# A change to a kernel

A Trainium2 kernel in raw Bass. Each change is traced through the code before it is run; then its result is given, and at the end why.

## The inputs

From the reference program:

~~~python
D_MODEL = 2048
BATCH = 1
SEQ = 256
DEPTH = 1
DEC_BATCH = 1
DEC_SEQ = 64
PAST_LEN = 256
CHUNK = 64
Q_BLOCK = 128
ATT_HEADS = 8
ATT_HD = 64
ATT_WIDTH = ATT_HEADS * 2 * ATT_HD
ROPE_DIM = ATT_HD // 4
ROPE_THETA = 500000.0
SSM_WIDTH = D_MODEL - ATT_WIDTH
SSM_P = 16
SSM_GROUPS = SSM_WIDTH // SSM_P
SSM_N = 64
DT_MIN = 0.001
DT_MAX = 0.1
IN_WIDTH = 3 * ATT_WIDTH + SSM_WIDTH
PEER_HEADS = 8
PEER_KEYS = 128
PEER_EXPERTS = PEER_KEYS * PEER_KEYS
PEER_QDIM = 256
PEER_HALF = PEER_QDIM // 2
PEER_TOPK = 16
PEER_BLOCK = 128
EPS = 1e-6
NEG_INF = -1e30
kernel_name = 'hymba_diffattn_s5_peer_stream_step'
~~~

The reference program's inputs, by name, type and shape:

~~~text
x_prompt: float32 [1, 256, 2048]
x_sample: float32 [1, 64, 2048]
cache_k: float32 [1, 1, 256, 8, 2, 64]
cache_v: float32 [1, 1, 256, 8, 128]
state_ssm_re: float32 [1, 1, 64, 64]
state_ssm_im: float32 [1, 1, 64, 64]
norm1_g: float32 [1, 2048]
w_in: float32 [1, 2048, 4096]
q_norm_g: float32 [1, 64]
k_norm_g: float32 [1, 64]
lambda_q1: float32 [1, 64]
lambda_k1: float32 [1, 64]
lambda_q2: float32 [1, 64]
lambda_k2: float32 [1, 64]
subln_g: float32 [1, 128]
ssm_a_re: float32 [1, 64, 64]
ssm_a_im: float32 [1, 64, 64]
ssm_log_dt: float32 [1, 64]
ssm_b_re: float32 [1, 64, 64, 16]
ssm_b_im: float32 [1, 64, 64, 16]
ssm_c_re: float32 [1, 64, 16, 64]
ssm_c_im: float32 [1, 64, 16, 64]
ssm_d: float32 [1, 1024]
w_glu: float32 [1, 1024, 1024]
b_glu: float32 [1, 1024]
w_out: float32 [1, 2048, 2048]
norm2_g: float32 [1, 2048]
w_peer_q: float32 [1, 2048, 2048]
peer_keys: float32 [1, 8, 2, 128, 128]
peer_u: float32 [1, 16384, 2048]
peer_v: float32 [1, 16384, 2048]
~~~

## The kernel

This version passes the check below. Parts that the changes do not touch are left out, as marked.

~~~python
import math
import numpy as np
import concourse.bass as bass
from concourse import mybir
from contextlib import ExitStack
F32 = mybir.dt.float32
F32R = mybir.dt.float32r
BF16 = mybir.dt.bfloat16
U32 = mybir.dt.uint32
I32 = mybir.dt.int32
ALU = mybir.AluOpType
ACT = mybir.ActivationFunctionType
AX = mybir.AxisListType
P = 128
D = 2048
T_PROMPT, T_SAMPLE = 256, 64
T = T_PROMPT + T_SAMPLE
TILES = [(0, 128), (128, 128), (256, 64)]
NT = len(TILES)
DC = D // P
COLS = 512
BLOCK = 2048
HEADS, HD = 8, 64
PAST = 256
SSM_P, GROUPS, SSM_N = 16, 64, 64
GP = GROUPS // 2
STEP = 8
CH_PROMPT, CH_SAMPLE = T_PROMPT // STEP, T_SAMPLE // STEP
CH = CH_PROMPT + CH_SAMPLE
SEG = CH_SAMPLE
SEGS = CH // SEG
PH, PK, TOPK = 8, 128, 16
# ... lines 33 to 35 left out
SLOTS = 4
SECS = [48, 48, 32]
SECTIONS = len(SECS)
SEC_AT = [sum(SECS[:s]) for s in range(SECTIONS)]
# ... lines 40 to 46 stand in the diff
B_IN, B_GLU = 0, N_IN
# ... lines 48 to 58 stand in the diff
        return ctx.enter_context(nc.sbuf_tensor(name, shape, dt))
    def sem(name):
        return ctx.enter_context(nc.semaphore(name))
    with ctx:
        ARENA = 43590
        ring = sb("ring", [P, SLOTS, BLOCK])
        ident = sb("ident", [P, P])
        iota = sb("iota", [P, PK])[:, :]
        with ExitStack() as front:
            arena = front.enter_context(nc.sbuf_tensor("arena", [P, ARENA], F32))
            small = front.enter_context(nc.sbuf_tensor("small", [P, 960], F32))
        with ExitStack() as front:
            xT = front.enter_context(nc.sbuf_tensor("xT", [P, DC, T], F32))[:, :, :]
# ... lines 72 to 81 stand in the diff
            n = math.prod(dims)
            used[0] += n
# ... lines 84 to 86 left out
        def at(word, *dims):
            n = math.prod(dims)
            assert word + n <= ARENA, (word, dims)
            r = arena[:, word:word + n]
            if len(dims) == 2:
                return r.rearrange("p (a b) -> p a b", a=dims[0])
            if len(dims) == 3:
                return r.rearrange("p (a b c) -> p a b c", a=dims[0], b=dims[1])
            return r
# ... lines 96 to 122 left out
        CA = [at(29696, GP, 128), at(25600, GP, 128)]
        tmp_ca = [at(33792, GP, 128), at(37888, GP, 128)]
        k7 = at(42016, 1024)
        Tm = at(33792, STEP, 1024)
        mask = at(43040, 2, 256)
        dmask = at(43552, 16)
        qkT = at(0, 16, T)
        ckT, cv = at(5120, HEADS, PAST), at(7168, 2, 1024)
        sm = [at(9216, 2, T), at(9856, 2, T), at(28672, 2, T)]
        wT = at(10496, 2, 3, 128)
        o_tok = at(11264, NT, 1024)
# ... lines 134 to 148 left out
        Y = at(17408, STEP * 1024)
# ... lines 150 to 153 left out
        xn2 = at(6144, NT, D)
# ... lines 155 to 160 left out
        base = 24576
# ... lines 162 to 167 left out
        gs = at(base + 2368, PH)
        gate, pick_i, pick_j = at(base + 2376, NT, 128), at(base + 2760, NT, 128), at(base + 3144, NT, 128)
# ... lines 170 to 187 stand in the diff
            t0 = LOW_AT[n] if p else TILES[n][0]
            return xd[:, 4 * j:4 * j + 4, t0:t0 + TILES[n][1]]
# ... lines 190 to 193 left out
        def bank(b, n=COLS):
            return psum[:, b, 0:n]
        names = """consts x0 x1 x2 ssq var std xn tr1 xT x1_hi x1_lo mask ca dk
            slot0 slot1 slot2 slot3 in_mm in_out in_fold u_saved s5in
            lam_e lam s5dt s5exp s5sin s5w k7mm k7out k7st tz v_out k_out
            hvar hstd qk_ready qk_tr qkT  xg cache s_mm s_sm s_mx s_exp w_ready w_tr wT wT_part pv o_out
# ... lines 200 to 206 stand in the diff
                self.eng, self.sem, self.n = eng, S[name], 0
            def add(self, ins):
                self.n += 1
                ins.then_inc(self.sem, 1)
# ... lines 211 to 225 left out
        @block.sync
# ... lines 227 to 240 stand in the diff
            sp.wait_ge(S["in_fold"], 2)
            for n, (t0, r) in enumerate(TILES):
                sp.dma_start(io["u_tmp"][t0:t0 + r, :], proj[0:r, 0, n, :]).then_inc(S["u_saved"], 16)
# ... lines 244 to 265 left out
            for half in range(2):
                cc = slice(512 * half, 512 * (half + 1))
# ... lines 268 to 277 left out
            for n, (t0, r) in enumerate(TILES):
                sp.dma_start(x2[0:r, n, :], io["x"][t0:t0 + r, :]).then_inc(S["x_re"], 16)
            sp.dma_start(keys, io["keys"]).then_inc(S["keys"], 16)
            with sp.Fori(0, N_OUT // SLOTS) as i:
                turn("w_out", 0, B_OUT, i)
            turn("w_pq", 0, B_PQ, 0)
# ... lines 284 to 304 stand in the diff
            for dst, src in S5IN:
                pool.dma_start(dst, src).then_inc(S["s5in"], 16)
            def low_parts(first, end):
                with pool.Fori(first // SLOTS, end // SLOTS) as i:
                    for k in range(SLOTS):
                        for q in range(4):
                            pool.wait_ge(S["w_hi"], i * (4 * SLOTS) + (4 * k + q + 1))
                            pool.tensor_tensor(w_parts[:, q, 1, :], ring[:, k, 512 * q:512 * (q + 1)], w_parts[:, q, 0, :].bitcast(F32),
                                               ALU.subtract).then_inc(S["w_lo"], 1)
# ... lines 314 to 345 left out
            pool.wait_ge(S["dk"], 2)
# ... lines 347 to 353 stand in the diff
                act.dma_start(dst, src).then_inc(S["consts"], 16)
            for n, (t0, r) in enumerate(TILES):
                act.wait_ge(S[f"x{n}"], 16)
                act.activation(sq_full[0:r, :], x_tok[0:r, n, :], ACT.Square, accum_out=ssq[0:r, n:n + 1]).then_inc(S["ssq"], 1)
# ... lines 358 to 361 left out
            def high_rows(j, part, ready, hi_s, src=None):
                for n, (t0, r) in enumerate(TILES):
                    m = NT * j + n
                    act.wait_ge(S[ready], m + 1)
                    rows = bank(4 + m % 4).rearrange("p (a b) -> p a b", a=4)[:, :, 0:r] if src is None else src[:, 4 * j:4 * j + 4, t0:t0 + r]
# ... lines 367 to 374 left out
            def high(i, b, turn=SLOTS):
                k = b % SLOTS
                act.wait_ge(S[f"slot{k}"], i * (16 * turn // SLOTS) + 16 * (b // SLOTS + 1))
                for q in range(4):
                    if not (isinstance(i, int) and i == b == 0):
                        act.wait_ge(S["w_used"], i * (4 * turn) + (4 * b + q - 3))
                    act.activation(w_parts[:, q, 0, :], ring[:, k, 512 * q:512 * (q + 1)], ACT.Copy).then_inc(S["w_hi"], 1)
# ... lines 382 to 392 left out
            def evac_in(i, c2):
                for n, (t0, r) in enumerate(TILES):
                    dst = proj[0:r, bass.ds(i, 1), n, c2 * COLS:(c2 + 1) * COLS].rearrange("p o n -> p (o n)")
# ... lines 396 to 441 left out
            for u in range(NT * HEADS):
                n, h = divmod(u, HEADS)
                r, kk = TILES[n][1], keys_of[n]
                for c in range(2):
                    act.wait_ge(S["s_mx"], u + 1)
                    act.activation(sm[u % 3][0:r, c, 0:kk], sm[u % 3][0:r, c, 0:kk], ACT.Exp,
                                   bias=nb[0:r, u % 2, c:c + 1], scale=HD ** -0.5,
                                   accum_out=z[0:r, u % 2, c:c + 1]).then_inc(S["s_exp"], 1)
# ... lines 450 to 467 left out
            for q in range(16):
                act.wait_ge(S["y_mm"], q + 1)
                dst = Y[0:CH, :].rearrange("p (j g n) -> p g j n", j=STEP, g=GROUPS)
# ... lines 471 to 491 left out
            for n, (t0, r) in enumerate(TILES):
                act.wait_ge(S["out_x"], 9 + n + 1)
                act.activation(xn2[0:r, n, :], x2[0:r, n, :], ACT.Square, accum_out=ssq[0:r, n:n + 1]).then_inc(S["ssq2"], 1)
# ... lines 495 to 499 left out
            def queries_out(c):
                act.wait_ge(S["w_used"], 4 * B_PQ + 16 * (c + 1))
# ... lines 502 to 507 stand in the diff
            for b in range(4, N_PQ):
                high(0, B_PQ + b)
                if b % 4 == 0:
                    queries_out(b // 4 - 1)
                if b > 4 and b % 4 == 1:
# ... lines 513 to 522 stand in the diff
                    act.wait_ge(S[f"gw{tb % 2}"], 16 * (tb // 2))
                act.wait_ge(S["gs_mm"], m + 1)
                stage = g_stage[tb % 2].rearrange("p (i t) -> p i t", t=GT)[:, :, 4 * part:4 * part + 4]
                act.activation(stage, bank(2 + m % 3).rearrange("p (t i) -> p i t", t=4), ACT.Copy).then_inc(S["gs_out"], 1)
                if part == GT // 4 - 1:
                    act.wait_ge(S["gs_out"], m + 1)
                    act.dma_start(io["g_tmp"][:, :, tb, :].rearrange("c p x -> p c x"),
                                  g_stage[tb % 2].rearrange("p (c x) -> p c x", c=GCH)).then_inc(S[f"gw{tb % 2}"], 16)
            def gates_in(c):
                if c >= 2:
                    act.wait_ge(S["e_w"], GI * (c - 1))
# ... lines 534 to 582 stand in the diff
            def tt(out, a, b, op):
                return dve.tensor_tensor(out, a, b, op)
            def var_of(dst, src, n):
                return dve.tensor_scalar(dst, src, 1.0 / n, EPS, ALU.mult, ALU.add)
            def norm_rows(src, dst, ssq_s, var_s, std_s, xn_s):
                for n, (t0, r) in enumerate(TILES):
                    dve.wait_ge(S[ssq_s], n + 1)
                    var_of(var[0:r, n:n + 1], ssq[0:r, n:n + 1], D).then_inc(S[var_s], 1)
# ... lines 591 to 604 left out
            def low_rows(j, parts, hi_s, lo_s, src=None):
                for n, (t0, r) in enumerate(TILES):
                    m = NT * j + n
                    rows = (bank(4 + m % 4).rearrange("p (a b) -> p a b", a=4)[:, :, 0:r] if src is None
# ... lines 609 to 626 left out
            mag, half, full = sm_[0], sm_[1], sm_[2]
# ... lines 628 to 847 left out
            for c in range(2):
                for n, (t0, r) in enumerate(TILES):
                    dve.wait_ge(S["glu_mm"], 3 * c + n + 1)
                    cc = slice(c * COLS, (c + 1) * COLS)
# ... lines 852 to 864 left out
            for c in range(4):
                for n, (t0, r) in enumerate(TILES):
                    dve.wait_ge(S["out_mm"], 3 * c + n + 1)
                    xx = x2[0:r, n, c * COLS:(c + 1) * COLS]
# ... lines 869 to 887 left out
            for c in range(4):
                for n, (t0, r) in enumerate(TILES):
                    dve.wait_ge(S["sc_out"], NT * c + n + 1)
                    at_c = slice(HC * n + 4 * c, HC * n + 4 * c + 4)
# ... lines 892 to 898 stand in the diff
                chain(tt(cand[0:r].rearrange("p h (a b) -> p h a b", a=TOPK), spread(s4[:, :, 0, :].unsqueeze(3), *four),
# ... lines 900 to 902 left out
                tt(gate[0:r, n, :].rearrange("p (h k) -> p h k", h=PH), fv[0:r], spread(fv[0:r, :, 0:1], r, PH, TOPK),
                   ALU.subtract).then_inc(S["gmx"], 1)
# ... lines 905 to 907 left out
                for c, (pu, pf, pick) in enumerate(((pa_u, pa, pick_i), (pb_u, pb, pick_j))):
                    flat = pf[0:r].rearrange("p h k -> p (h k)")
                    chain(dve.tensor_copy(flat, pu[0:r]))
                    chain(tt(eq_k[0:r], spread(iota[0:r, 0:TOPK].unsqueeze(1), r, PH * TOPK, TOPK),
                             spread(flat.unsqueeze(2), r, PH * TOPK, TOPK), ALU.is_equal))
# ... lines 913 to 935 stand in the diff
                    dve.wait_ge(S["gs_mm"], 2 * (e - 1))
                if e:
                    dve.wait_ge(S["one"], 2 * e)
                tt(eqA, all_keys, ii, ALU.is_equal).then_inc(S["eqa"], 1)
# ... lines 940 to 993 stand in the diff
                for n, (t0, r) in enumerate(TILES):
# ... lines 995 to 1047 left out
                            pe.sem_inc(S["w_used"], 1)
# ... lines 1049 to 1187 left out
            def product(out, q, column, moving, start, stop):
                c = slice(column, column + 128)
                pe.matmul(out, w_parts[:, q, 0, c], moving(0), start=start, stop=False)
                pe.matmul(out, w_parts[:, q, 0, c], moving(1), start=False, stop=False)
                return pe.matmul(out, w_parts[:, q, 1, c], moving(0), start=False, stop=stop)
# ... lines 1193 to 1216 left out
            def spread_gates(m):
                pe.wait_ge(S["one"], 2 * (m // 2 + 1))
                if m >= 3:
                    pe.wait_ge(S["gs_out"], m - 2)
                for t in range(4):
                    k = 4 * (m % 2) + t
# ... lines 1223 to 1291 stand in the diff
    b = w.reshape(rows // COLS, 4, P, columns // COLS, COLS).transpose(3, 0, 2, 1, 4)
    if order is not None:
# ... lines 1294 to 1298 left out
def kernel(**inputs):
# ... lines 1300 to 1307 left out
    for n, (t0, r) in enumerate(TILES):
# ... lines 1309 to 1311 left out
    for n in range(2):
        q_chunk = (np.arange(P) + 128 * n) // 64
        mask[:, n] = np.where(np.arange(256)[None, :] // 64 <= q_chunk[:, None], 0.0, -1e30)
    dmask = np.zeros((P, SSM_P), np.float32)
# ... lines 1316 to 1323 stand in the diff
        "norm1_g": a["norm1_g"][0].reshape(DC, P).T, "norm2_g": a["norm2_g"][0].reshape(DC, P).T,
# ... lines 1325 to 1334 left out
        "keys": a["peer_keys"][0].transpose(3, 0, 1, 2).reshape(P, D),
# ... lines 1336 to 1342 stand in the diff
    io = {k: nc.dram_tensor(f"in_{k}", v.shape, F32, kind="ExternalInput").ap() for k, v in arrays.items()}
    outs = {"y": (T, D), "k_all": (T, 1024), "v_all": (T, 1024), "states": (P, 2, 2 * GP)}
    for k, shape in outs.items():
# ... lines 1346 to 1351 stand in the diff
    y, k, v, st = (np.asarray(res[f"out_{n}"]) for n in outs)
# ... lines 1353 to 1356 left out
~~~

## The check

Each version is built for the chip and then run in the instruction-level simulator with its race detector on. The run must end, and the outputs must be finite and agree with the reference within bounds. A version can fail by a data race, a semaphore race, a deadlock, NaN or inf, wrong values, a read of memory that it has not written, or a refusal by the build. The simulator fills memory that was never written with NaN and refuses most reads of bytes that still belong to an earlier tile.

## Change 1, to the kernel above

~~~diff
--- before.py
+++ after.py
@@ -40,7 +40,10 @@
 GI = 8
 GCH = PK // GI
 GT = 16
-GTB = T // GT
+TP = T_PROMPT
+GTB = TP // GT
+PICKS = PH * TOPK
+PICKED = PICKS // 2
 LOW = -3.0e38
 TWO_PI = (6.28125, 0.0019350051879882812, 3.0199159819e-07)
 N_IN, N_GLU, N_OUT, N_PQ = 32, 4, 16, 16
@@ -48,11 +51,19 @@
 B_OUT = B_GLU + N_GLU
 B_PQ = B_OUT + N_OUT
 B_EXP = B_PQ + N_PQ
-GATE_EXP = 23
-GATE_FIRST, GATE_LAST = 25, 45
+GATE_EXP, GATE_FIRST, GATE_LAST, SAMPLE_EXP, SAMPLE_IDS = 22, 25, 37, 43, 46
 def gate_batches(block):
-    blocks, total = GATE_LAST - GATE_FIRST + 1, T // 4
+    blocks, total = GATE_LAST - GATE_FIRST + 1, TP // 4
     return [m for m in range(total) if GATE_FIRST + m * blocks // total == block]
+def gather_at(section, product, k):
+    if product == "v":
+        slot = (k, SECS[0] + SECS[1] + k, 0)[section] if section == 0 else (None, k, SECS[1] + SECS[2] + k)[section]
+    else:
+        slot = (None, SECS[0] + k, SECS[1] + k)[section]
+    if slot is None:
+        return []
+    late = section == 2 or section == 1 and product == "v"
+    return [PICKED * late + n for n in range(PICKED) if 6 + n * 88 // PICKED == slot]
 def build(nc, io):
     ctx = ExitStack()
     def sb(name, shape, dt=F32):
@@ -72,10 +83,10 @@
         with ExitStack() as front:
             front.enter_context(nc.sbuf_tensor("arena_before_xn2T", [P, 12288], F32))
             xn2T = front.enter_context(nc.sbuf_tensor("xn2T", [P, DC, T], F32))[:, :, :]
-        experts = sb("experts", [P, 28960])
+        experts = sb("experts", [P, 29392])
         x_parts = sb("x_parts", [P, 2, DC, T], F32R)
         w_parts = sb("w_parts", [P, 4, 2, 512], F32R)
-        h_parts = sb("h_parts", [P, 2, 2, T], F32R)
+        h_parts = sb("h_parts", [P, 2, 2, TP], F32R)
         psum = ctx.enter_context(nc.psum_tensor("psum", [P, 8, COLS], F32))
         used = [0]
         def stat(*dims):
@@ -170,18 +181,25 @@
         def ex(word, n, dt=F32):
             r = experts[:, word:word + n]
             return r if dt == F32 else r.bitcast(dt)
-        H = ex(0, max(SECS) * T).rearrange("p (i t) -> p i t", i=max(SECS))
-        gstream = [ex(15360 + GI * T * i, GI * T) for i in range(2)]
-        acc = ex(20480, DC * T).rearrange("p (a b) -> p a b", a=DC)
-        g_stage = [ex(20480 + GT * PK * i, GT * PK) for i in range(2)]
-        oneB = [ex(24576 + 1024 * i, 1024).rearrange("p (t j) -> p t j", t=8) for i in range(2)]
-        oneA = [ex(26624 + 1024 * i, 1024).rearrange("p (t j) -> p t j", t=8) for i in range(2)]
-        gT, iT, jT = (ex(15360 + T * i, T) for i in range(3))
-        x3 = ex(0, NT * D).rearrange("p (a b) -> p a b", a=NT)
+        H = ex(0, max(SECS) * TP).rearrange("p (i t) -> p i t", i=max(SECS))
+        gstream = [ex(12288 + GI * TP * i, GI * TP) for i in range(2)]
+        acc = ex(16384, DC * TP).rearrange("p (a b) -> p a b", a=DC)
+        rows = [ex(20480 + D * i, D) for i in range(3)]
+        xs = ex(26624, D)
+        accs = ex(26624, D)
+        g_stage = [ex(12288 + GT * PK * i, GT * PK) for i in range(2)]
+        oneB = [ex(20480 + 1024 * i, 1024).rearrange("p (t j) -> p t j", t=8) for i in range(2)]
+        oneA = [ex(22528 + 1024 * i, 1024).rearrange("p (t j) -> p t j", t=8) for i in range(2)]
+        gT, iT, jT = (ex(28104 + TP * i, TP) for i in range(3))
+        eid_f, eid = ex(28872, PICKS), ex(29000, PICKS, U32)
+        ids = ex(29128, PICKED, U32)
+        gs_, dots, coef = (ex(29192 + PICKED * i, PICKED) for i in range(3))
+        x3 = ex(0, 2 * D).rearrange("p (a b) -> p a b", a=2)
         def a_block(s):
             return B_EXP + 2 * SEC_AT[s]
-        def b_block(s, half):
-            return a_block(s) + SECS[s] + half * SECS[s] // 2
+        def b_block(s):
+            return a_block(s) + SECS[s]
+        B_DVE = b_block(0)
         xd = x_parts[:, :, :, :].rearrange("p a d t -> p (a d t)").rearrange("p (d c) -> p d c", d=DC)
         LOW_AT = (384, 512, 320)
         def dense_part(p, j, n):
@@ -200,7 +218,8 @@
             ovar ostd o_ready xs ug_tr ug wt_tr wt f_mm f_out hp hc h_out y_mm y_gl y_save y_in0 y_in1
             yT_tr y_hi y_lo glu_mm glu_b glu_s s_ready mix_tr mix_hi mix_lo x_re out_mm out_x bg
             ssq2 var2 std2 xn2 tr2 xn2T keys x_hi qT sc_mm sc_out gmx gex picks pick_tr
-            x_lo w_hi w_lo w_used iota_ps eqa one gs_mm gs_out gw0 gw1 gm0 gm1 h_g e_w g_lo g_hi e_o e_acc x_sv x_bk fin_tr fin y_out dve rec""".split()
+            x_lo w_hi w_lo w_used iota_ps eqa one gs_mm gs_out gw0 gw1 gm0 gm1 h_g e_w v_lo h_hi h_lo e_o e_acc x_sv x_bk fin_tr fin y_out
+            xs_sv eid sid xs_in xs_ok gr0 gr1 gr2 row_used gelu_s sa_in ys ys_out dve rec""".split()
         S = {n: sem(n) for n in names}
         class Chain:
             def __init__(self, eng, name):
@@ -227,14 +246,14 @@
         def _(sp):
             for n, (t0, r) in enumerate(TILES):
                 sp.dma_start(x_tok[0:r, n, :], io["x"][t0:t0 + r, :]).then_inc(S[f"x{n}"], 16)
-            def turn(source, first, base, i, free=True):
+            def turn(source, first, base, i, free="w_lo", since=0):
                 for s in range(SLOTS):
                     src = io[source][bass.ds(i * SLOTS + (first + s), 1)].rearrange("o p n -> (o p) n")
                     if free:
-                        sp.wait_ge(S["w_lo"], i * (4 * SLOTS) + 4 * (base + s - SLOTS + 1))
+                        sp.wait_ge(S[free], i * (4 * SLOTS) + 4 * (base + s - SLOTS + 1 - since))
                     sp.dma_start(ring[:, s, :], src).then_inc(S[f"slot{s}"], 16)
             sp.wait_ge(S["x2"], 16)
-            turn("w_in", 0, B_IN, 0, free=False)
+            turn("w_in", 0, B_IN, 0, free=None)
             with sp.Fori(1, N_IN // SLOTS // 2) as i:
                 turn("w_in", 0, B_IN, i)
             sp.wait_ge(S["in_out"], 2 * NT)
@@ -284,21 +303,31 @@
             sp.wait_ge(S["out_x"], 12)
             for n, (t0, r) in enumerate(TILES):
                 sp.dma_start(io["x_tmp"][t0:t0 + r, :], x2[0:r, n, :]).then_inc(S["x_sv"], 16)
+            sp.wait_ge(S["xn2"], NT)
+            sp.dma_start(io["xs_tmp"], xn2[0:T_SAMPLE, 2, :]).then_inc(S["xs_sv"], 16)
             with sp.Fori(1, N_PQ // SLOTS) as i:
                 turn("w_pq", 0, B_PQ, i)
             for s in range(SECTIONS):
-                with sp.Fori(0, SECS[s] // SLOTS) as i:
-                    turn("peer_u", SEC_AT[s], a_block(s), i)
-                with sp.Fori(0, SECS[s] // SLOTS) as i:
-                    turn("peer_v", SEC_AT[s], b_block(s, 0), i)
-            sp.wait_ge(S["g_lo"], 2 * PK)
+                if s == 0:
+                    with sp.Fori(0, SECS[0] // SLOTS) as i:
+                        turn("peer_u", 0, a_block(0), i)
+                    turn("peer_v", 0, b_block(0), 0)
+                else:
+                    with sp.Fori(0, SECS[s] // SLOTS) as i:
+                        turn("peer_u", SEC_AT[s], a_block(s), i, "v_lo", B_DVE)
+                with sp.Fori(1 if s == 0 else 0, SECS[s] // SLOTS) as i:
+                    turn("peer_v", SEC_AT[s], b_block(s), i, "v_lo", B_DVE)
+            sp.wait_ge(S["h_lo"], SEC_AT[2] + 16)
             sp.wait_ge(S["x_sv"], 16 * NT)
-            for n, (t0, r) in enumerate(TILES):
-                sp.dma_start(x3[0:r, n, :], io["x_tmp"][t0:t0 + r, :]).then_inc(S["x_bk"], 16)
-            for n, (t0, r) in enumerate(TILES):
-                sp.wait_ge(S["fin"], 4 * (n + 1))
-                sp.dma_start(io["y"][t0:t0 + r, :], x3[0:r, n, :]).then_inc(S["y_out"], 16)
-            sp.wait_ge(S["y_out"], 16 * NT)
+            for n in range(2):
+                sp.dma_start(x3[:, n, :], io["x_tmp"][P * n:P * (n + 1), :]).then_inc(S["x_bk"], 16)
+            for j in range(2):
+                cc = slice(1024 * j, 1024 * (j + 1))
+                sp.wait_ge(S["fin"], 4 * (j + 1))
+                for n in range(2):
+                    sp.dma_start(io["y"][P * n:P * (n + 1), cc], x3[:, n, cc]).then_inc(S["y_out"], 16)
+            sp.wait_ge(S["y_out"], 64)
+            sp.wait_ge(S["ys_out"], 16)
         @block.gpsimd
         def _(pool):
             pool.wait_ge(S["x2"], 16)
@@ -347,7 +376,17 @@
             for j in range(STEP):
                 n = SSM_P * (j + 1)
                 pool.dma_start(Tm[0:n, j, :], k7[P - n:P, :]).then_inc(S["k7st"], 16)
-            low_parts(B_GLU, B_EXP + 2 * PK)
+            low_parts(B_GLU, B_DVE)
+            pool.wait_ge(S["sid"], 64)
+            pool.wait_ge(S["gs_mm"], TP // 4)
+            for g in range(2 * PICKED):
+                b, k = g % 3, g % PICKED
+                if g == 2:
+                    pool.wait_ge(S["xs_ok"], 1)
+                if g >= 3:
+                    pool.wait_ge(S["row_used"], g - 2)
+                table = io["peer_u_rows"] if g < PICKED else io["peer_v"].rearrange("k p n -> (k p) n")
+                pool.indirect_dma_start(rows[b], None, table, bass.IndirectOffsetOnAxis(ap=ids[:, k:k + 1], axis=0)).then_inc(S[f"gr{b}"], 16)
         @block.scalar
         def _(act):
             for dst, src in CONSTS:
@@ -502,6 +541,8 @@
                 for k in range(4):
                     act.activation(qT[:, 4 * c + k, :], bank(4 * (c % 2) + k, T), ACT.Copy).then_inc(S["qT"], 1)
             def scores_out(c):
+                if c == 0:
+                    act.wait_ge(S["xs_sv"], 16)
                 for n, (t0, r) in enumerate(TILES):
                     act.wait_ge(S["sc_mm"], NT * c + n + 1)
                     act.activation(sc[0:r, n, COLS * c:COLS * (c + 1)], psum[0:r, 4 * (c % 2) + n, :], ACT.Copy).then_inc(S["sc_out"], 1)
@@ -513,10 +554,15 @@
                     scores_out(b // 4 - 1)
             high(0, a_block(0))
             queries_out(3)
-            def gelu(s, i, k):
-                act.wait_ge(S["w_used"], i * 16 + 4 * (a_block(s) + k + 1))
-                act.activation(H[:, bass.ds(i * 4 + k, 1), :].rearrange("p o t -> p (o t)"), bank(k % 2, T),
-                               ACT.Gelu_apprx_tanh).then_inc(S["h_g"], 1)
+            def gelu(s, k):
+                act.wait_ge(S["w_used"], 4 * (a_block(s) + k + 1))
+                act.activation(H[:, k, :], bank(k % 2, TP), ACT.Gelu_apprx_tanh).then_inc(S["h_g"], 1)
+            def hidden_high(s, k):
+                g = SEC_AT[s] + k
+                if k >= 2:
+                    act.wait_ge(S["w_used"], 4 * (b_block(s) + k - 1))
+                act.wait_ge(S["e_w"], g + 1)
+                act.activation(h_parts[:, k % 2, 0, :], H[:, k, :], ACT.Copy).then_inc(S["h_hi"], 1)
             def gates_out(m):
                 tb, part = divmod(m, GT // 4)
                 if part == 0 and tb >= 2:
@@ -534,49 +580,60 @@
                 act.dma_start(gstream[c % 2], io["g_tmp"][c].rearrange("p b x -> p (b x)")).then_inc(S[f"gm{c % 2}"], 16)
             act.wait_ge(S["x_sv"], 16 * NT)
             for s in range(SECTIONS):
-                a, b0, n = a_block(s), b_block(s, 0), SECS[s]
+                a, b0, n = a_block(s), b_block(s), SECS[s]
                 if s:
-                    act.wait_ge(S["e_w"], SEC_AT[s])
-                    act.wait_ge(S["g_lo"], 2 * SEC_AT[s])
-                    high(0, a + 1)
-                    gelu(s, 0, 0)
-                    for k in range(2, SLOTS):
-                        high(0, a + k)
-                        gelu(s, 0, k - 1)
-                    with act.Fori(1, n // SLOTS) as i:
-                        for k in range(SLOTS):
-                            high(i, a + k)
-                            gelu(s, i + (-1 if k == 0 else 0), (k - 1) % SLOTS)
-                    high(0, b0)
-                    gelu(s, n // SLOTS - 1, SLOTS - 1)
-                else:
-                    for b in range(n):
-                        high(0, a + b + 1)
-                        gelu(0, 0, b)
-                        if b == 0:
-                            scores_out(3)
-                        if b == GATE_EXP:
-                            for t in range(NT):
-                                r = TILES[t][1]
-                                act.wait_ge(S["gmx"], t + 1)
-                                act.activation(gate[0:r, t, :], gate[0:r, t, :], ACT.Exp).then_inc(S["gex"], 1)
+                    act.wait_ge(S["h_lo"], SEC_AT[s])
+                for b in range(n):
+                    if b == n - 1:
+                        if s == 0:
+                            act.wait_ge(S["sid"], 64)
+                            act.wait_ge(S["xs_sv"], 16)
+                            act.dma_start(rows[2], io["g2_row"].partition_broadcast(P)).then_inc(S["xs_in"], 16)
+                            for half in range(2):
+                                act.dma_start(xs[64 * half:64 * half + 64, :], io["xs_tmp"]).then_inc(S["xs_in"], 16)
+                        hidden_high(s, 0)
+                    high(0, a + b + 1)
+                    gelu(s, b)
+                    if s == 0 and b == 0:
+                        scores_out(3)
+                    if s == 0 and b in (GATE_EXP, SAMPLE_EXP):
+                        for t in (0, 1) if b == GATE_EXP else (2,):
+                            r = TILES[t][1]
+                            act.wait_ge(S["gmx"], t + 1)
+                            act.activation(gate[0:r, t, :], gate[0:r, t, :], ACT.Exp).then_inc(S["gex"], 1)
+                    if s == 0:
                         for m in gate_batches(b):
                             gates_out(m)
-                    act.wait_ge(S["gw0"], 16 * (GTB // 2))
-                    act.wait_ge(S["gw1"], 16 * (GTB // 2))
-                    gates_in(0)
-                    gates_in(1)
-                for k in range(n // 2):
-                    if k:
-                        high(0, b0 + k)
-                    c = SEC_AT[s] // GI + k // 4
-                    if k % 4 == 1 and 1 <= c < GCH - 1:
+                        if b == GATE_LAST + 2:
+                            act.wait_ge(S["gw0"], 16 * (GTB // 2))
+                            act.wait_ge(S["gw1"], 16 * (GTB // 2))
+                            gates_in(0)
+                            gates_in(1)
+                        if b == SAMPLE_IDS:
+                            act.wait_ge(S["eid"], 1)
+                            act.wait_ge(S["picks"], NT)
+                            for half in range(2):
+                                to, of = slice(64 * half, 64 * half + 64), slice(PICKED * half, PICKED * (half + 1))
+                                act.dma_start(ids[to, :], eid[0:T_SAMPLE, of]).then_inc(S["sid"], 16)
+                                act.dma_start(gs_[to, :], gate[0:T_SAMPLE, 2, of]).then_inc(S["sid"], 16)
+                for k in range(n):
+                    if k + 1 < n:
+                        hidden_high(s, k + 1)
+                    c = (SEC_AT[s] + k) // GI
+                    if k % GI == 2 and 1 <= c < GCH - 1:
                         gates_in(c + 1)
-                with act.Fori(n // 8, n // 4) as i:
-                    for k in range(SLOTS):
-                        high(i, b0 + k)
-                if s + 1 < SECTIONS:
-                    high(0, a_block(s + 1))
+                    if k + 1 < n or s + 1 < SECTIONS:
+                        high(0, b0 + k + 1)
+                    if s == 1 and k == 1:
+                        act.wait_ge(S["row_used"], PICKED)
+                        act.activation(coef, dots, ACT.Gelu_apprx_tanh).then_inc(S["gelu_s"], 1)
+                    if s == 2 and k == 21:
+                        act.wait_ge(S["row_used"], 2 * PICKED)
+                        act.dma_start(rows[0][0:T_SAMPLE, :], accs[64:128, :]).then_inc(S["sa_in"], 16)
+                        act.dma_start(rows[1][0:T_SAMPLE, :], io["x_tmp"][T_PROMPT:T, :]).then_inc(S["sa_in"], 16)
+                    if s == 2 and k == 28:
+                        act.wait_ge(S["ys"], 2)
+                        act.dma_start(io["y"][T_PROMPT:T, :], rows[0][0:T_SAMPLE, :]).then_inc(S["ys_out"], 16)
         @block.vector
         def _(dve):
             chain = Chain(dve, "dve")
@@ -892,7 +949,8 @@
                     top16(r, lambda k: sc[0:r, n, PK * (4 * c + k):PK * (4 * c + k + 1)], lambda k: sv[0:r, HC * n + 4 * c + k, :],
                           lambda k: si[0:r, k, :], lambda k: sc2[0:r, k, :], 4)
                     chain(dve.tensor_copy(sif[0:r, at_c], si[0:r]))
-            for n, (t0, r) in enumerate(TILES):
+            def picks_of(n):
+                r = TILES[n][1]
                 four = (r, PH, TOPK, TOPK)
                 s4 = sv[0:r, HC * n:HC * (n + 1)].rearrange("p (h c) k -> p h c k", c=2)
                 f4 = sif[0:r, HC * n:HC * (n + 1)].rearrange("p (h c) k -> p h c k", c=2)
@@ -913,23 +971,28 @@
                     e4 = eq_k[0:r].rearrange("p (h k) a -> p h k a", h=PH)
                     chain(tt(e4, e4, spread(f4[:, :, c, :].unsqueeze(2), *four), ALU.mult))
                     chain(dve.tensor_reduce(pick[0:r, n, :], eq_k[0:r], AX.X, ALU.add))
-            for n, (t0, r) in enumerate(TILES):
+            def gates_of(n):
+                r = TILES[n][1]
                 dve.wait_ge(S["gex"], n + 1)
                 g3 = gate[0:r, n, :].rearrange("p (h k) -> p h k", h=PH)
                 chain(dve.tensor_reduce(gs[0:r], g3, AX.X, ALU.add))
                 chain(dve.reciprocal(gs[0:r], gs[0:r]))
                 tt(g3, g3, spread(gs[0:r].unsqueeze(2), r, PH, TOPK), ALU.mult).then_inc(S["picks"], 1)
                 dve.wait_ge(S["picks"], n + 1)
+            picks_of(0)
+            picks_of(1)
+            gates_of(0)
+            gates_of(1)
             dve.tensor_copy(psum[:, 7, 0:PK], iota).then_inc(S["iota_ps"], 1)
-            dve.wait_ge(S["pick_tr"], NT)
-            for n, (t0, r) in enumerate(TILES):
+            dve.wait_ge(S["pick_tr"], 2)
+            for n in range(2):
                 for k, dst in enumerate((gT, iT, jT)):
-                    chain.add(dve.tensor_copy(dst[:, t0:t0 + r], psum[:, 4 + n, 128 * k:128 * k + r]))
+                    chain.add(dve.tensor_copy(dst[:, P * n:P * (n + 1)], psum[:, 4 + n, 128 * k:128 * (k + 1)]))
             chain.wait()
             dve.wait_ge(S["iota_ps"], 1)
             all_keys = spread(psum[:, 7, 0:PK].unsqueeze(1), P, 8, PK)
             eqA = psum[:, 5:7, :].rearrange("p b (t j) -> p (b t) j", t=4)
-            for e in range(T // 8):
+            for e in range(TP // 8):
                 eight = slice(8 * e, 8 * e + 8)
                 jj, ii, gg = (spread(w[:, eight].unsqueeze(2), P, 8, PK) for w in (jT, iT, gT))
                 if e >= 2:
@@ -940,54 +1003,96 @@
                 tt(oneB[e % 2], all_keys, jj, ALU.is_equal).then_inc(S["one"], 1)
                 dve.wait_ge(S["eqa"], e + 1)
                 tt(oneA[e % 2], eqA, gg, ALU.mult).then_inc(S["one"], 1)
-            def h_split(h, done, k, used):
-                hi, lo = h_parts[:, k % 2, 0, :], h_parts[:, k % 2, 1, :]
-                if used is not None:
-                    dve.wait_ge(S["w_used"], used)
-                dve.tensor_scalar(hi, h, 1.0, None, ALU.mult).then_inc(S["g_hi"], 1)
-                dve.wait_ge(S["g_hi"], done)
-                tt(lo, h, hi.bitcast(F32), ALU.subtract).then_inc(S["g_lo"], 1)
+            picks_of(2)
+            chain(dve.scalar_tensor_tensor(eid_f[0:T_SAMPLE, :], pick_i[0:T_SAMPLE, 2, :], float(PK), pick_j[0:T_SAMPLE, 2, :], ALU.mult, ALU.add))
+            dve.tensor_copy(eid[0:T_SAMPLE, :], eid_f[0:T_SAMPLE, :]).then_inc(S["eid"], 1)
+            gates_of(2)
+            def low(b, q):
+                dve.wait_ge(S["w_hi"], 4 * b + q + 1)
+                tt(w_parts[:, q, 1, :], ring[:, b % SLOTS, 512 * q:512 * (q + 1)], w_parts[:, q, 0, :].bitcast(F32),
+                   ALU.subtract).then_inc(S["v_lo"], 1)
             def weighted(s, k):
                 g = SEC_AT[s] + k
                 c = g // GI
-                h = H[:, k, :]
+                h = H[:, k, :].rearrange("p (b t) -> p b t", t=GT)
                 if g % GI == 0:
                     dve.wait_ge(S[f"gm{c % 2}"], 16 * (c // 2 + 1))
                 dve.wait_ge(S["h_g"], g + 1)
                 gate_k = gstream[c % 2].rearrange("p (b i t) -> p b i t", i=GI, t=GT)[:, :, g % GI, :]
-                tt(h.rearrange("p (b t) -> p b t", t=GT), h.rearrange("p (b t) -> p b t", t=GT), gate_k, ALU.mult).then_inc(S["e_w"], 1)
-                dve.wait_ge(S["e_w"], g + 1)
-                h_split(h, 2 * SEC_AT[s] + k + 1, k, 4 * b_block(s, 0) + 2 * (k - 1) if k >= 2 else None)
-            def again(s, i, k):
-                h = H[:, bass.ds(i * 8 + k, 1), :].rearrange("p o t -> p (o t)")
-                h_split(h, i * 8 + (2 * SEC_AT[s] + SECS[s] + k + 1), k, i * 16 + (4 * b_block(s, 1) + 2 * (k - 1)))
+                tt(h, h, gate_k, ALU.mult).then_inc(S["e_w"], 1)
+            def hidden_low(s, k):
+                dve.wait_ge(S["h_hi"], SEC_AT[s] + k + 1)
+                tt(h_parts[:, k % 2, 1, :], H[:, k, :], h_parts[:, k % 2, 0, :].bitcast(F32), ALU.subtract).then_inc(S["h_lo"], 1)
+            def gathered(g):
+                row, k = rows[g % 3], g % PICKED
+                dve.wait_ge(S[f"gr{g % 3}"], 16 * (g // 3 + 1))
+                if g < PICKED:
+                    dve.scalar_tensor_tensor(row, row, 1.0, xs, ALU.mult, ALU.mult, accum_out=dots[:, k:k + 1]).then_inc(S["row_used"], 1)
+                elif k == 0:
+                    dve.tensor_scalar(accs, row, coef[:, 0:1], None, ALU.mult).then_inc(S["row_used"], 1)
+                else:
+                    dve.wait_ge(S["row_used"], g)
+                    dve.scalar_tensor_tensor(accs, row, coef[:, k:k + 1], accs, ALU.mult, ALU.add).then_inc(S["row_used"], 1)
+            def evacuate(s, p):
+                b = (p + 2) % 8
+                if p % 2:
+                    dve.wait_ge(S["w_used"], 4 * b_block(s) + 4 * SECS[s] - 3 + p // 2)
+                else:
+                    dve.wait_ge(S["e_o"], 4 * s + p // 2 + 1)
+                a = acc[:, 2 * p:2 * p + 2, :].rearrange("p a b -> p (a b)")
+                if s == 0:
+                    dve.tensor_copy(a, bank(b)).then_inc(S["e_acc"], 1)
+                else:
+                    tt(a, bank(b), a, ALU.add).then_inc(S["e_acc"], 1)
+            weighted(0, 0)
             for s in range(SECTIONS):
+                for b in range(SECS[s] if s else 0):
+                    for q in range(3):
+                        low(a_block(s) + b, q)
+                    if b == 0:
+                        evacuate(s - 1, 6)
+                    for g in gather_at(s, "u", b):
+                        gathered(g)
+                    low(a_block(s) + b, 3)
+                    if b == 0:
+                        evacuate(s - 1, 7)
+                    elif b <= 6:
+                        evacuate(s - 1, b - 1)
+                    if b == SECS[s] - 1:
+                        weighted(s, 0)
                 for k in range(SECS[s]):
-                    weighted(s, k)
-                again(s, 0, 0)
-                for half in range(2):
-                    for k in range(8):
-                        if k % 4 == 3:
-                            dve.wait_ge(S["w_used"], 4 * b_block(s, half) + 2 * SECS[s] - 1 + k // 4)
-                        else:
-                            dve.wait_ge(S["e_o"], 6 * (2 * s + half) + k - k // 4 + 1)
-                        a = acc[:, 8 * half + k, :]
-                        if s == 0:
-                            dve.tensor_copy(a, bank((k + 2) % 8, T)).then_inc(S["e_acc"], 1)
-                        else:
-                            tt(a, bank((k + 2) % 8, T), a, ALU.add).then_inc(S["e_acc"], 1)
-                    if half == 0:
-                        for k in range(1, 8):
-                            again(s, 0, k)
-                        with dve.Fori(1, SECS[s] // 8) as i:
-                            for k in range(8):
-                                again(s, i, k)
-            dve.wait_ge(S["x_bk"], 16 * NT)
-            for n, (t0, r) in enumerate(TILES):
-                for j in range(4):
-                    dve.wait_ge(S["fin_tr"], 4 * n + j + 1)
-                    xx = x3[0:r, n, COLS * j:COLS * (j + 1)]
-                    tt(xx, psum[0:r, (4 * n + j) % 8, :], xx, ALU.add).then_inc(S["fin"], 1)
+                    j = b_block(s) + k
+                    low(j, 0)
+                    if k + 1 < SECS[s]:
+                        weighted(s, k + 1)
+                    low(j, 1)
+                    hidden_low(s, k)
+                    low(j, 2)
+                    for g in gather_at(s, "v", k):
+                        gathered(g)
+                    low(j, 3)
+                    if s == 0 and k == 1:
+                        dve.wait_ge(S["xs_in"], 48)
+                        tt(xs, xs, rows[2], ALU.mult).then_inc(S["xs_ok"], 1)
+                        dve.wait_ge(S["xs_ok"], 1)
+                    if s == 1 and k == 4:
+                        dve.wait_ge(S["gelu_s"], 1)
+                        chain(tt(coef, coef, gs_, ALU.mult))
+                    if s == 2 and k == 25:
+                        y, old = rows[0][0:T_SAMPLE, :], rows[1][0:T_SAMPLE, :]
+                        dve.wait_ge(S["sa_in"], 32)
+                        tt(y, y, accs[0:T_SAMPLE, :], ALU.add).then_inc(S["ys"], 1)
+                        dve.wait_ge(S["ys"], 1)
+                        tt(y, y, old, ALU.add).then_inc(S["ys"], 1)
+            for p in range(8):
+                evacuate(SECTIONS - 1, p)
+            dve.wait_ge(S["x_bk"], 32)
+            for j in range(4):
+                for n in range(2):
+                    m = 2 * j + n
+                    dve.wait_ge(S["fin_tr"], m + 1)
+                    xx = x3[:, n, COLS * j:COLS * (j + 1)]
+                    tt(xx, bank((m + 2) % 8), xx, ALU.add).then_inc(S["fin"], 1)
         @block.tensor
         def _(pe):
             def transposes(src_of, ready, tr, out, quads):
@@ -1223,69 +1328,74 @@
                     ins = pe.matmul(psum[:, 2 + m % 3, PK * t:PK * (t + 1)], oneB[m // 2 % 2][:, k, :], oneA[m // 2 % 2][:, k, :],
                                     start=True, stop=True)
                 ins.then_inc(S["gs_mm"], 1)
+            def hidden(s, i, b, waits):
+                for q in range(4):
+                    if s == 0:
+                        pe.wait_ge(S["w_lo"], i * 16 + (4 * (a_block(s) + b) + q + 1))
+                    else:
+                        pe.wait_ge(S["v_lo"], i * 16 + (4 * (a_block(s) + b - B_DVE) + q + 1))
+                    for d in range(4):
+                        dc = 4 * q + d
+                        if dc == 0 and waits == "acc":
+                            pe.wait_ge(S["e_acc"], 8 * (s - 1) + b + 1)
+                        if dc == 0 and waits == "gelu":
+                            pe.wait_ge(S["h_g"], i * 4 + (SEC_AT[s] + b - 1))
+                        ins = product(bank(b % 2, TP), q, 128 * d, lambda p: x_parts[:, p, dc, 0:TP], dc == 0, dc == DC - 1)
+                    ins.then_inc(S["w_used"], 1)
+            def outputs(s, i, k, first=False, last=False):
+                n = SECS[s]
+                pe.wait_ge(S["h_lo"], i * 4 + (SEC_AT[s] + k + 1))
+                for q in range(4):
+                    pe.wait_ge(S["v_lo"], i * 16 + (4 * (b_block(s) + k - B_DVE) + q + 1))
+                    for d in range(4):
+                        dd = 4 * q + d
+                        if first and dd == 12:
+                            pe.wait_ge(S["h_g"], SEC_AT[s] + n - 1)
+                        if first and dd == 14:
+                            pe.wait_ge(S["h_g"], SEC_AT[s] + n)
+                        out = psum[:, (dd // 2 + 2) % 8, TP * (dd % 2):TP * (dd % 2 + 1)]
+                        ins = product(out, q, 128 * d, lambda p: h_parts[:, k % 2, p, :], first and dd % 2 == 0, last and dd % 2 == 1)
+                        if last and d == 1:
+                            ins.then_inc(S["e_o"], 1)
+                    ins.then_inc(S["w_used"], 1)
             for s in range(SECTIONS):
                 n = SECS[s]
-                def block_in(i, b, free=True):
-                    if free:
-                        pe.wait_ge(S["h_g"], i * 4 + (SEC_AT[s] + b - 1))
-                    for q in range(4):
-                        pe.wait_ge(S["w_lo"], i * 16 + (4 * (a_block(s) + b) + q + 1))
-                        for d in range(4):
-                            dc = 4 * q + d
-                            ins = product(bank(b % 2, T), q, 128 * d, lambda p: x_parts[:, p, dc, :], dc == 0, dc == DC - 1)
-                        ins.then_inc(S["w_used"], 1)
                 if s == 0:
                     for b in range(n):
-                        block_in(0, b, b >= 2)
+                        hidden(0, 0, b, "gelu" if b >= 2 else None)
                         if b == 0:
                             key_scores(3)
-                        if b == GATE_EXP + 1:
-                            for t in range(NT):
-                                r = TILES[t][1]
+                        if b == GATE_EXP + 2:
+                            for t in range(2):
                                 pe.wait_ge(S["picks"], t + 1)
-                                for k, src in enumerate((gate, pick_i, pick_j)):
-                                    ins = pe.transpose(psum[:, 4 + t, 128 * k:128 * k + r], src[0:r, t, :], ident[0:r, 0:r])
+                                for k, of in enumerate((gate, pick_i, pick_j)):
+                                    ins = pe.transpose(psum[:, 4 + t, 128 * k:128 * (k + 1)], of[:, t, :], ident[:, :])
                                 ins.then_inc(S["pick_tr"], 1)
                         for m in gate_batches(b):
                             spread_gates(m)
-                    pe.wait_ge(S["gs_out"], 4 * GTB)
+                    pe.wait_ge(S["gs_out"], TP // 4)
                 else:
-                    pe.wait_ge(S["e_acc"], 16 * s)
-                    with pe.Fori(0, n // SLOTS) as i:
+                    for b in range(SLOTS):
+                        hidden(s, 0, b, "gelu" if b >= 2 else "acc")
+                    with pe.Fori(1, n // SLOTS) as i:
                         for b in range(SLOTS):
-                            block_in(i, b)
-                for half in range(2):
-                    def experts_out(i, first=False, last=False):
-                        for k in range(SLOTS):
-                            for q in range(4):
-                                ii = q // 2
-                                if q % 2 == 0:
-                                    pe.wait_ge(S["g_lo"], i * 8 + (2 * SEC_AT[s] + n * half + 2 * k + ii + 1))
-                                pe.wait_ge(S["w_lo"], i * 16 + (4 * (b_block(s, half) + k) + q + 1))
-                                start, stop = first and k == ii == 0, last and k == 3 and ii == 1
-                                for d in range(4):
-                                    dd = 4 * (q % 2) + d
-                                    if start and half == 0 and dd >= 6:
-                                        pe.wait_ge(S["h_g"], SEC_AT[s] + n - (7 - dd))
-                                    if start and half:
-                                        pe.wait_ge(S["e_acc"], 16 * s + dd + 1)
-                                    ins = product(bank((dd + 2) % 8, T), q, 128 * d, lambda p: h_parts[:, ii, p, :], start, stop)
-                                    if stop and d < 3:
-                                        ins.then_inc(S["e_o"], 1)
-                                ins.then_inc(S["w_used"], 1)
-                    experts_out(0, first=True)
-                    with pe.Fori(1, n // 8 - 1) as i:
-                        experts_out(i)
-                    experts_out(n // 8 - 1, last=True)
-            for n, (t0, r) in enumerate(TILES):
-                for j in range(4):
-                    m = 4 * n + j
-                    if m == 0:
-                        pe.wait_ge(S["e_acc"], 16 * SECTIONS)
-                    if m >= 8:
-                        pe.wait_ge(S["fin"], m - 7)
+                            hidden(s, i, b, "gelu")
+                    pe.wait_ge(S["e_acc"], 8 * s)
+                for k in range(SLOTS):
+                    outputs(s, 0, k, first=k == 0)
+                with pe.Fori(1, n // SLOTS - 1) as i:
+                    for k in range(SLOTS):
+                        outputs(s, i, k)
+                for k in range(n - SLOTS, n):
+                    outputs(s, 0, k, last=k == n - 1)
+            pe.wait_ge(S["e_acc"], 8 * (SECTIONS - 1) + 2)
+            for j in range(4):
+                for n in range(2):
+                    m = 2 * j + n
+                    if n == 0:
+                        pe.wait_ge(S["e_acc"], 8 * (SECTIONS - 1) + 2 * (j + 1))
                     for k in range(4):
-                        ins = pe.transpose(psum[0:r, m % 8, 128 * k:128 * k + 128], acc[:, 4 * j + k, t0:t0 + r], ident[:, :])
+                        ins = pe.transpose(psum[:, (m + 2) % 8, 128 * k:128 * (k + 1)], acc[:, 4 * j + k, P * n:P * (n + 1)], ident[:, :])
                     ins.then_inc(S["fin_tr"], 1)
 def stream(w, order=None):
     rows, columns = w.shape
@@ -1316,8 +1426,6 @@
     dmask[P - SSM_P:] = np.eye(SSM_P)
     skip = np.concatenate([np.zeros((P - SSM_P, GROUPS), np.float32), a["ssm_d"][0].reshape(GROUPS, SSM_P).T])
     u = a["peer_u"][0].reshape(PK, P, DC, P)
-    v = a["peer_v"][0].reshape(PK // 2, 2, P, 2, 1024)
-    v = [v[SEC_AT[s] // 2:(SEC_AT[s] + SECS[s]) // 2].transpose(3, 0, 2, 1, 4).reshape(SECS[s], P, BLOCK) for s in range(SECTIONS)]
     arrays = {
         "x": x, "ident": np.eye(P, dtype=np.float32), "iota": np.arange(P, dtype=np.float32), "rope": rope.reshape(P, -1),
         "mask": mask, "dmask": dmask, "skip": skip,
@@ -1336,7 +1444,8 @@
         "w_in": stream(a["w_in"][0], [6, 7, 0, 1, 2, 3, 4, 5]),
         "w_glu": stream(a["w_glu"][0]), "w_out": stream(a["w_out"][0]), "w_pq": stream(a["w_peer_q"][0]),
         "peer_u": u.transpose(0, 3, 2, 1).reshape(PK, P, BLOCK),
-        "peer_v": np.concatenate(v),
+        "peer_v": a["peer_v"][0].reshape(PK, P, BLOCK),
+        "peer_u_rows": a["peer_u"][0], "g2_row": a["norm2_g"][0],
     }
     arrays = {k: np.ascontiguousarray(v) for k, v in arrays.items()}
     nc = bacc.Bacc("TRN2", target_bir_lowering=False, num_devices=1)
@@ -1346,6 +1455,7 @@
         io[k] = nc.dram_tensor(f"out_{k}", shape, F32, kind="ExternalOutput").ap()
     for k, n in (("u_tmp", 1024), ("y_tmp", 1024), ("x_tmp", D)):
         io[k] = nc.dram_tensor(k, (T, n), F32, kind="Internal").ap()
+    io["xs_tmp"] = nc.dram_tensor("xs_tmp", (T_SAMPLE, D), F32, kind="Internal").ap()
     io["g_tmp"] = nc.dram_tensor("g_tmp", (GCH, P, GTB, GI * GT), F32, kind="Internal").ap()
     build(nc, io)
     res = run_bass_kernel_spmd(nc, [{f"in_{k}": v for k, v in arrays.items()}], core_ids=[0]).results[0]
~~~

### Trace

1. Hunks in order.
- Constants: GTB becomes 16. PICKS=128, PICKED=64, and `gather_at` schedules 128 gathers.
- Allocation: `experts` grows from 28960 to 29392 words, and `h_parts` shrinks to [P,2,2,256].
- Views: H, gstream, acc, rows, xs/accs, g_stage, oneA/oneB, gT/iT/jT, eid, ids, gs_, dots and coef are placed anew.
- Semaphores: g_hi and g_lo go. v_lo, h_hi, h_lo, xs_*, gr0-2, row_used, gelu_s, sa_in, ys and others arrive.
- SP: turns wait on `w_lo` or `v_lo`. xs_tmp is saved, and y is stored by column halves.
- Pool: `low_parts` ends at B_DVE, then indirect gathers run.
- ACT: `hidden_high`, sample gates and id moves are added.
- DVE: the sample picks come late, followed by weight low parts, gathers and `evacuate`.
- PE: 256-token products, with two output rows per bank.
- Host: peer_v is no longer split, `peer_u_rows` and `g2_row` are added, and xs_tmp is declared.

2. Views inside `experts`. H is 48*256 = 12288. gstream covers 12288..16384, acc 16384..20480, rows 20480..26624, xs 26624..28672. gT, iT and jT cover 28104..28872. eid_f ends at 29000, eid at 29128, ids at 29192, coef at 29384, against a size of 29392. All fit.

3. SBUF total in words. ring 8192, ident 128, iota 128, experts 29392, x_parts 10240, w_parts 4096, h_parts 1024: 53200 words, or 212800 bytes. The Trainium skill gives about 208 KiB usable, 212992 bytes. It fits with little to spare, barring padding.

4. What do the later tensors lie over? `arena` and `small` are entered on `front`, which closes before `experts` is allocated. `arena_before_xn2T` shows that each such stack begins again at the same base. So from that base arena is 0..43590 and small, its start padded, 43592..44552. Before the change: experts to 28960, x_parts to 39200, w_parts to 43296, h_parts to 44576. Only h_parts touched small, and it was written only in the expert phase. After the change: x_parts 29392..39632, w_parts 39632..43728, h_parts 43728..44752.

5. Thus w_parts passes the start of small by 43728-43592 = 136 words. `w_parts` is [P,4,2,512]. Offset 3960 is q=3 (3072), part 1 (3584), column 376. So `w_parts[:, 3, 1, 376:512]` is `small[:, 0:136]`. `ARENA = 43590` is not in the diff. What `stat` returns is left out, though its counter `used` and the 960-word `small` belong together, and a counter from zero fills word 0 first.

6. Is w_parts live while small is? Pool writes `w_parts[:, q, 1, :]` for every block from w_in up to `B_DVE`, DVE writes it from there on, and PE reads it, in `product` among others. ssq, var, nb and z are small per-row operands used in between. For example, norm 2 writes `ssq[0:r, n:n + 1]` after `out_x`, and DVE reads it in `var_of`. Pool's low write for q=3 waits only for `w_hi`, which need not cover DVE's use of these statistics. Which statistic occupies the first 136 words is in left-out lines, but something does unless small is unused. An unordered pair of Pool write and DVE/ACT access would be a data race. An ordered overwrite would give a wrong constant.

7. Does the shift break arena users too? mask (43040..43552) already lay partly under w_parts, and k7 lay wholly under it. dmask at 43552..43568 now falls under w_parts as well. Its load is not printed, so nothing is claimed.

8. Gather schedule. Section 0 v uses slots 0..47. The first gather has slot 6, at k=6, after `xs_ok` at k=1. Section 1 u uses 48..95, and n=63 gives 6+5544//64 = 92, at b=44. Late gathers: section 1 v 0..47, section 2 u 48..79, section 2 v 80..111. Their first is at k=6, after coef at k=4. Their last is slot 92, at k=12, before the `row_used` wait of 128 at k=21. The counts agree.

9. Row buffers. Pool waits for `gs_mm` 64, so PE has finished with oneA and oneB below 24576 before rows[0] and rows[1] are filled. g=2 waits for `xs_ok`, because rows[2] holds g2. Each later gather waits for `row_used` g-2, which frees the same buffer. Each gr semaphore can have only one DMA outstanding, so 16 per trip is exact.

10. Ids. i*128+j is below 16384, and `(k p) n` gives that row of peer_v, while `peer_u_rows` is the plain table. Picks 64..127 go to partitions 64..127 and xs is loaded twice. The final move of `accs[64:128]` adds the halves. The indirect DMA is issued from GpSimd, as the DMA page requires.

11. Ring handover. `turn("peer_v", 0, b_block(0), 0)` asks at s=3 for w_lo 4*B_DVE, exactly Pool's total. Section 0's i=1, s=0 asks for 16+4*(-3) = 4 v_lo, the first DVE block. No cycle appears.

12. PSUM. Output pair p sits in bank (p+2)%8. At k=0 the pair's first half starts with `first and dd % 2 == 0`, clearing the bank's bits, and the second half overwrites clear bits. dd=12 reaches bank 0 and dd=14 bank 1, guarded by h_g n-1 and n. The evacuation of p=7 waits for w_used 4*b_block+4n, the last product. p=6 waits for the e_o of q=3's d=1, and PE then writes another bank. At section 1, hidden b=0 writes bank 0 and waits for e_acc 1, but pair 6 (bank 0) would be order 7 by its number. With `8 * (s - 1) + b + 1`, b=0 needs one evacuation, and DVE does `evacuate(s - 1, 6)` first at b=0 and 7 second. So banks 0 and 1 are free in that order. This closes.

13. The late `picks_of(2)` reuses cand and eq_k, whose addresses are left out. No conflict can be shown. sv and sif lie at or above base only by guess.

14. Weighing. Gathers, counts, ring and PSUM groups hold. The finding is the 432-word growth, which pushes w_parts 136 words into small. With statistics there read by DVE and ACT while Pool writes low parts, the race detector is forecast to report a data race first, with wrong values as the alternative. The doubt is in the unseen `stat` lines.

Verdict before the run: it fails with a data race (chance of passing: 36 in 100).

### Result

The version read memory that it had not written, or went out of bounds.

~~~text
RuntimeError: Attempt to read data for sbuf tensor small (id: 10) accessed memory that's potentially conflicting with
  - w_parts (line 70, 
~~~

## Trying a fix

Step 5 already found this: `w_parts` overruns the start of `small` by 136 words, and the message names that pair; its list is cut after "line 70". The enlarged `experts` sets it off. A repair must restore `w_parts` to its old start, which also clears `dmask`, unlike a larger `ARENA`.

~~~diff
--- before.py
+++ after.py
@@ -84,8 +84,9 @@
             front.enter_context(nc.sbuf_tensor("arena_before_xn2T", [P, 12288], F32))
             xn2T = front.enter_context(nc.sbuf_tensor("xn2T", [P, DC, T], F32))[:, :, :]
-        experts = sb("experts", [P, 29392])
+        experts = sb("experts", [P, 28960])
         x_parts = sb("x_parts", [P, 2, DC, T], F32R)
         w_parts = sb("w_parts", [P, 4, 2, 512], F32R)
         h_parts = sb("h_parts", [P, 2, 2, TP], F32R)
+        sample_sb = sb("sample_sb", [P, 384])
         psum = ctx.enter_context(nc.psum_tensor("psum", [P, 8, COLS], F32))
         used = [0]
@@ -192,7 +193,7 @@
         oneA = [ex(22528 + 1024 * i, 1024).rearrange("p (t j) -> p t j", t=8) for i in range(2)]
         gT, iT, jT = (ex(28104 + TP * i, TP) for i in range(3))
-        eid_f, eid = ex(28872, PICKS), ex(29000, PICKS, U32)
-        ids = ex(29128, PICKED, U32)
-        gs_, dots, coef = (ex(29192 + PICKED * i, PICKED) for i in range(3))
+        eid_f, eid = sample_sb[:, 256:384], sample_sb[:, 0:128].bitcast(U32)
+        ids = sample_sb[:, 128:192].bitcast(U32)
+        gs_, dots, coef = (sample_sb[:, 192 + PICKED * i:192 + PICKED * (i + 1)] for i in range(3))
         x3 = ex(0, 2 * D).rearrange("p (a b) -> p a b", a=2)
         def a_block(s):
~~~

`w_parts` ends at 43296 again. `h_parts` and the new tensor lie over `small`, but are written only in the expert phase, likely after its last use. The total is 53152 words, below the failing version's 53200. `eid_f` shares words with `dots` and `coef`; the gathers come only after `eid` was copied and moved, so that sharing is ordered. Later expert-phase faults, hidden so far, remain the main doubt, above all views reused by `picks_of(2)`. Chance of passing: 62 in 100.

The patched version passed the check.

The run confirms that no refused read is left once `w_parts` ends at 43296; the patched version was not run on a chip. The patch cures the fault and gives up no part of the change; `eid_f` now shares words with `dots` and `coef`. No run tested the hunks alone. "A repair must restore `w_parts` to its old start" is too strong: `ARENA` at 43728 or above would also keep `small` off `w_parts`, but `dmask`, and perhaps the newly covered half of `mask`, would have to move too. That `small` is no longer read once `h_parts` and `sample_sb` are written rests on the pass, since the lines of `stat` and many uses of `small` are left out.

## Why change 1 failed

The check's text gives the rule: the simulator refuses most reads of bytes that still belong to an earlier tile. The message reports such a conflict between a read of `small` and `w_parts`; which view of `small` was read is not printed. Before the change, 296 words lay between the end of `w_parts` and the start of `small`, so no low-part write could reach `small`.

The addresses really coincide, so a chip would likely read low weight parts as a statistic or constant (not run).

The trace in hindsight. Steps 4 to 6 reached the cause. Step 14 chose the wrong class: "the race detector is forecast to report a data race first". Step 6 had allowed only "an unordered pair" or "an ordered overwrite". It assumed that a cross-tensor overlap is judged by ordering alone, although the check's own text names a refusal that needs no unordered pair.

Step 7 left `dmask` open. At 43552..43568 it is `w_parts[:, 3, 1, 336:352]` in the failing version, a second overlap that the enlarged `experts` created; the patched version takes `w_parts` off it again. Whether that overlap alone would have failed is not run. Step 7 rightly says that `mask` already lay partly under `w_parts`, but does not add that the change covers it wholly. The 36 percent for passing was high beside a proven overlap with a buffer of statistics.

To carry over. When a tensor grows in a layout where scoped tensors share a base with later ones, recompute every later end against each fixed offset such as `ARENA`. If a live read falls on bytes another named tensor writes, expect this simulator's ownership refusal as well as a race.
